# A change to a kernel

A Trainium2 kernel in Tile. Each change is traced through the code before it is run; then its result is given, and at the end why.

## The inputs

From the reference program:

~~~python
D_MODEL = 2048
BATCH = 1
SEQ = 256
DEPTH = 1
D_MIX = D_MODEL
ATTN_WIDTH = D_MIX // 2
SSM_WIDTH = D_MIX - ATTN_WIDTH
DIFF_HEAD_DIM = 64
N_DIFF_HEADS = ATTN_WIDTH // (2 * DIFF_HEAD_DIM)
SSM_GROUP = 16
N_SSM_GROUPS = SSM_WIDTH // SSM_GROUP
SSM_STATE = 64
D_FF = ((8 * D_MODEL) // 3 + 255) // 256 * 256
Q_BLOCK = 128
DT_MIN = 1e-3
DT_MAX = 1e-1
LN_EPS = 1e-5
RMS_EPS = 1e-5
DEEPNORM_ALPHA = (2 * DEPTH) ** 0.25
DEEPNORM_BETA = (8 * DEPTH) ** -0.25
FFN_RES_WEIGHT = 0.5
N_SUBLAYERS = 3
IN_COLS = 3 * ATTN_WIDTH + SSM_WIDTH
kernel_name = 'hymba_style_diffattn_s5_macaron_deepnorm_adaln'
~~~

The reference program's inputs, by name, type and shape:

~~~text
x: float32 [1, 256, 2048]
c: float32 [1, 2048]
w_cond: float32 [1, 2048, 18432]
b_cond: float32 [1, 18432]
ffn1_w1: float32 [1, 2048, 5632]
ffn1_w3: float32 [1, 2048, 5632]
ffn1_w2: float32 [1, 5632, 2048]
w_in: float32 [1, 2048, 4096]
lambda_q1: float32 [1, 64]
lambda_k1: float32 [1, 64]
lambda_q2: float32 [1, 64]
lambda_k2: float32 [1, 64]
subln_g: float32 [1, 128]
ssm_a_re: float32 [1, 64, 64]
ssm_a_im: float32 [1, 64, 64]
ssm_log_dt: float32 [1, 64]
ssm_b_re: float32 [1, 64, 64, 16]
ssm_b_im: float32 [1, 64, 64, 16]
ssm_c_re: float32 [1, 64, 16, 64]
ssm_c_im: float32 [1, 64, 16, 64]
ssm_d: float32 [1, 1024]
glu_w: float32 [1, 1024, 1024]
glu_b: float32 [1, 1024]
w_out: float32 [1, 2048, 2048]
ffn2_w1: float32 [1, 2048, 5632]
ffn2_w3: float32 [1, 2048, 5632]
ffn2_w2: float32 [1, 5632, 2048]
ln_g: float32 [1, 3, 2048]
ln_b: float32 [1, 3, 2048]
~~~

## The kernel

This version passes the check below. Parts that the changes do not touch are left out, as marked.

~~~python
import math
from contextlib import ExitStack
import numpy as np
import concourse.bass as bass
import concourse.tile as tile
from concourse import mybir
from concourse.masks import make_identity
F32 = mybir.dt.float32
F32R = mybir.dt.float32r
I32 = mybir.dt.int32
AF = mybir.ActivationFunctionType
ALU = mybir.AluOpType
AX = mybir.AxisListType
D = 2048
T = 256
F = 5632
NK = D // 128
NF = F // 128
ALPHA = 2.0 ** 0.25
EPS = 1e-5
LAMBDA_INIT = 0.8 - 0.6 * math.exp(0.0)
PIECES = ((0, 16), (16, 16), (32, 12))
NH = 8
NG = 32
NSLAB = 12
GVB = 4
CH = 1024
# ... lines 28 to 34 stand in the diff
R_MX = (0.6, 1.0)
R_F2 = (1.0, 0.4)
R_SW = 72
AFF = (1, 66)
O_AT = (61, 69)
H_AT = 21
AV_AT = (57, 65)
S5_AT = 17
S5_STEP = 4
LOAD_X = 222
Z_AT = (230, 234)
MAGIC = 12582912.0
NEG = -1.0e30
class Later:
    def __init__(self, engine):
        self.engine, self.ops = engine, []
    def __getattr__(self, name):
        def call(out, *a, **k):
# ... lines 53 to 55 left out
            self.ops.append((0.07 + n / 960.0, lambda: getattr(self.engine, name)(out, *a, **k)))
# ... lines 57 to 60 left out
class Job:
    def __init__(self, mm, src, post=None, hold=False):
        self.mm, self.src, self.hold = mm, src, hold
        self.pre, self.post = [], [post] if post else []
def tile_layer(tc, A, out):
    nc = tc.nc
    V, S, PE, SP, GP = nc.vector, nc.scalar, nc.tensor, nc.sync, nc.gpsimd
    with ExitStack() as ctx:
        sb = ctx.enter_context(tc.tile_pool(name="sb", bufs=1))
        ring = ctx.enter_context(tc.tile_pool(name="ring", bufs=2))
# ... lines 71 to 75 left out
        def psum():
            return psp.tile([128, 512], F32, tag="ps", name="ps")
        def slab(name, dt=F32):
            return sb.tile([128, D], dt, tag="slab", name=name, bufs=NSLAB)
        def small(shape, name, bufs=2, dt=F32, tag=None):
            return tmp.tile(shape, dt, tag=tag or name, name=name, bufs=bufs)
        def w1(shape, name):
            return small(shape, name, 5, tag="w1")
        def w2(shape, name):
            return small(shape, name, 3, tag="w2")
# ... lines 86 to 94 left out
        ones = sb.tile([128, 1], F32, tag="ones", name="ones")
        V.memset(ones, 1.0)
# ... lines 97 to 101 left out
        shapes = dict(cT=(NK,), bcT=(9, NK), lngT=(3, NK), lnbT=(3, NK), s5a=(3, NG), s5d=(8,), glub=(8,), sublng=(1,))
        sizes = {k: int(np.prod(v)) for k, v in shapes.items()}
        cst = sb.tile([128, sum(sizes.values())], F32, tag="cst", name="cst")
        SP.dma_start(cst, A["cst"])
        view, o = {}, 0
        for k, v in shapes.items():
            x = cst[:, o:o + sizes[k]]
            view[k] = x.rearrange("p (a b) -> p a b", a=v[0]) if len(v) == 2 else x
            o += sizes[k]
        cT, bcT, lngT, lnbT, s5a, s5d, glub, sublng = (view[k] for k in shapes)
        lamv = w1([128, 4, 64], "lamv")
        SP.dma_start(lamv, A["lamv"].rearrange("(o a) b -> o a b", o=1).to_broadcast([128, 4, 64]))
        sc = sb.tile([128, NK], F32, tag="sc", name="sc")
        S.activation(sc, cT, AF.Silu)
        lam = sb.tile([128, 1], F32, tag="lam", name="lam")
        growD = dram.tile([3, D], F32, tag="growD", name="growD")
        scrA = dram.tile([8, 128, 1024], F32, tag="scrA", name="scrA")
        scrB = dram.tile([8, 128, D], F32, tag="scrB", name="scrB")
        KD = dram.tile([8, 128, 128], F32, tag="KD", name="KD")
        sD = dram.tile([1024, 4, 64], F32, tag="sD", name="sD")
# ... lines 122 to 133 stand in the diff
                rows = A["w_cond"][kt * 128:(kt + 1) * 128]
                if kind == "p":
                    SP.dma_start(t.rearrange("p (b x) -> p b x", b=2), rows[:, blk * D:(blk + 2) * D]
                                 .rearrange("p (b q x) -> p b q x", b=2, q=4)[:, :, i, :])
                else:
                    SP.dma_start(t, rows[:, blk * D + i * 1024:blk * D + (i + 1) * 1024])
                gv_tiles[n] = t
                gv_n["load"] += 1
        def gv_step():
            n = gv_n["done"]
            gv_load(n + GVB)
# ... lines 145 to 164 stand in the diff
                def finish():
                    p, gs, bt = P.pop("p"), GS[blk][:, ks], BT[blk][:, ks]
                    V.scalar_tensor_tensor(out=gs, in0=p[:, 4:8], scalar=1.0, in1=bcT[:, blk + 1, ks],
                                           op0=ALU.add, op1=ALU.add)
                    if blk == 0:
                        V.tensor_tensor(bt, p[:, 0:4], bcT[:, blk, ks], op=ALU.add)
                    else:
                        sub = blk // 3 - 1
                        V.tensor_tensor(bt, lnbT[:, sub, ks], gs, op=ALU.mult)
                        V.tensor_tensor(bt, bt, bcT[:, blk, ks], op=ALU.add)
                        V.tensor_tensor(bt, bt, p[:, 0:4], op=ALU.add)
                        V.tensor_tensor(gs, gs, lngT[:, sub, ks], op=ALU.mult)
                    st["ready", blk, i] = True
                    if ("xT", blk, i) in st:
                        modulate(blk, i)
# ... lines 180 to 182 left out
            sub = blk // 3
            def gate(q):
                def go():
                    p = psum()[0:1, :]
                    PE.matmul(p, ones, a[:, (q % 2) * 512:(q % 2 + 1) * 512], start=True, stop=False,
                              skip_group_check=True)
                    for j in range(4):
                        PE.matmul(p[:, j * 128:(j + 1) * 128], bcT[:, blk, 4 * q + j:4 * q + j + 1], ident,
                                  start=False, stop=j == 3, skip_group_check=True)
                    g = w2([1, 512], "grow")
                    V.tensor_scalar(g, p, 1.0, 1.0 if sub == 1 else 0.5, op0=ALU.add, op1=ALU.mult)
                    GP.dma_start(growD[sub:sub + 1, q * 512:(q + 1) * 512], g)
                    if q == 3:
                        st["ready", blk] = True
# ... lines 197 to 199 left out
        def modulate(blk, q):
            x = st.pop(("xT", blk, q))
            for k in range(4 * q, 4 * q + 4):
                put(kx(st["U"][0], k), kx(st["U"][1], k), x[:, (k % 4) * T:(k % 4 + 1) * T],
                    GS[blk][:, k:k + 1], BT[blk][:, k:k + 1], k % 2)
        pending = []
        def gv_later(n, f):
            pending.append(f)
# ... lines 208 to 211 left out
            stream.later(n, go)
        def gv_until(*key):
            while key not in st:
                if pending:
                    pending.pop(0)()
                else:
                    gv_step()
        def drain():
            st["gv_credit"] += st["gv_rate"]
            while st["gv_credit"] >= 1.0:
                st["gv_credit"] -= 1.0
                if gv_n["done"] < len(gv_order):
                    gv_step()
            st["s5_credit"] = min(st["s5_credit"], st["s5_rate"]) + st["s5_rate"]
            while bg5 and st["s5_credit"] > 0.0:
                cost, f = bg5.pop(0)
                f()
                st["s5_credit"] -= cost
        def drain_s5():
            while bg5:
                bg5.pop(0)[1]()
# ... lines 233 to 237 left out
        def pslab(name):
            return st["ph"].tile([128, D], F32, tag="pslab", name=name)
        def vexp(V, o, x, take, n=NG):
# ... lines 241 to 285 left out
        def cmul(V, ore, oim, ar, ai, br, bi, t1, t2, conj_im=False):
# ... lines 287 to 295 left out
        def s5_prep():
# ... lines 297 to 300 left out
            dt, mag, cs, sn, lr, li, kr, ki, u, v, r4, c4, s4, q1, q2, q3, q4 = (p2() for _ in range(17))
            W = {}
# ... lines 303 to 343 left out
            def quarter(q):
                def load():
# ... lines 346 to 348 left out
            def quarter_ops(q):
                g0 = 8 * q
                def go():
                    B = [v3(W["f"][1][:, 1280:1792], i) for i in range(4)]
# ... lines 353 to 366 left out
            def pads(b):
                def go():
                    X = W["X"][b % 2].rearrange("p (r g j e h) -> p r g j e h", r=2, g=4, j=4, e=2)
# ... lines 370 to 381 left out
            def mats(b):
                def go():
                    X, Fb, est = W["X"][b % 2], W["f"][b % 2], W["est"]
                    for r in range(2):
# ... lines 386 to 389 left out
                        S.copy(est[:, r * 512:(r + 1) * 512], p)
                    S.dma_start(scrA[b, :, 0:1024], est)
                    S.dma_start(scrB[b, :, 0:1280], Fb[:, 0:1280])
                    pk = psum()
                    for g in range(4):
                        for r in range(2):
                            PE.matmul(pk[32 * g:32 * g + 32, 0:128],
# ... lines 397 to 399 left out
                    ks = small([128, 128], "ks", 2)
                    S.copy(ks, pk[:, 0:128])
# ... lines 402 to 404 left out
            def tables(hf):
                g0 = 16 * hf
                def go():
                    if hf == 0:
                        for k in ("a", "b", "f", "X", "est", "dI", "c0"):
                            W.pop(k)
                        W["cs"], W["rt"] = slab("tabc"), slab("tabr")
                    x = W["cs"].rearrange("p (r g c) -> p r g c", r=2, c=64)
# ... lines 413 to 428 left out
                    def store():
                        d = scrB[4 * hf:4 * hf + 4, :, 1280:2048].rearrange("b p (r x) -> p b r x", r=3)
                        for r in range(3):
                            src = W["cs"][:, r * 1024:(r + 1) * 1024] if r < 2 else W["rt"][:, 0:1024]
                            GP.dma_start(d[:, :, r, :], src.rearrange("p (b x) -> p b x", b=4))
                        if hf == 1:
                            W.clear()
# ... lines 436 to 444 left out
                if q < 3:
                    rest += [(0.1, quarter(q + 1)), wait(4.0)]
            rest += [(0.0, tables(0)), wait(3.0), (0.0, tables(1))]
            return first, rest
        def lam_prep():
            pr = w1([128, 2, 64], "lampr")
            V.tensor_tensor(pr, lamv[:, 0:4:2, :], lamv[:, 1:4:2, :], op=ALU.mult)
            sm, ex = small([128, 2], "lams", 1), small([128, 2], "lame", 1)
            V.tensor_reduce(sm, pr, axis=AX.X, op=ALU.add)
            vexp(V, ex, sm, cells(w1([128, 256], "lamc")), 2)
            V.tensor_tensor(lam, ex[:, 0:1], ex[:, 1:2], op=ALU.subtract)
            V.tensor_scalar(lam, lam, LAMBDA_INIT, None, op0=ALU.add)
        class Stream:
            def __init__(self):
# ... lines 459 to 465 stand in the diff
                self.q += jobs
            def load_to(self, k):
                while self.ld < min(k, len(self.q), self.limit):
                    t = ring.tile([128, CH], F32, tag="raw", name="raw", bufs=RAW)
                    src = self.q[self.ld].src
# ... lines 471 to 492 stand in the diff
                    for f in self.due.pop(self.done, []):
                        f()
                    self.done += 1
                    if not j.hold:
                        self.split_to(self.done + AHEAD)
                        drain()
            def flush(self):
                while self.due:
                    for f in self.due.pop(min(self.due)):
                        f()
        stream = Stream()
        def pairs(name):
            return [slab(name + "h", F32R) for _ in range(2)], [slab(name + "l", F32R) for _ in range(2)]
        def kx(tiles, k, t0=0, t1=T):
            return tiles[k // 8][:, (k % 8) * T + t0:(k % 8) * T + t1]
        def put(hi, lo, src, scale, bias, on_act=0):
            f = w1([128, T], "uf")
            S.activation(f, src, AF.Identity, scale=scale, bias=bias)
            if on_act:
                S.copy(hi, f)
            else:
                V.tensor_copy(hi, f)
            V.tensor_tensor(lo, f, hi.bitcast(F32), op=ALU.subtract)
        mid = {}
        def between(k):
            if k in mid:
                mid.pop(k)()
        def form_a(p, hi, lo, UH, UL, k0, first, last):
            for k in range(8):
                w = hi[:, k * 128:(k + 1) * 128]
                PE.matmul(p, w, kx(UH, k0 + k), start=first and k == 0, stop=False)
                PE.matmul(p, w, kx(UL, k0 + k), start=False, stop=False)
            for k in range(8):
                PE.matmul(p, lo[:, k * 128:(k + 1) * 128], kx(UH, k0 + k), start=False, stop=last and k == 7)
        def form_b1(p, hi, lo, AH, AL, k0, t, first, last, c0=0, c1=512):
            ts = slice(t * 128, t * 128 + 128)
            p = p[:, 0:c1 - c0]
            for i in range(2):
                w = hi[:, i * 512 + c0:i * 512 + c1]
                PE.matmul(p, kx(AH, k0 + i, ts.start, ts.stop), w, start=first and i == 0, stop=False, skip_group_check=True)
                PE.matmul(p, kx(AL, k0 + i, ts.start, ts.stop), w, start=False, stop=False, skip_group_check=True)
            for i in range(2):
                PE.matmul(p, kx(AH, k0 + i, ts.start, ts.stop), lo[:, i * 512 + c0:i * 512 + c1],
                          start=False, stop=last and i == 1, skip_group_check=True)
        def form_b(pd, hi, lo, AH, AL, k0, first, last):
            for t, p in enumerate(pd):
                if isinstance(p, tuple):
                    for i in range(2):
                        form_b1(p[i], hi, lo, AH, AL, k0, t, first, last, 256 * i, 256 * i + 256)
                else:
                    form_b1(p, hi, lo, AH, AL, k0, t, first, last)
        def last_block(B, ops, db, sub):
            held = []
            def mk(k0, first, last, src):
                def mm(hi, lo):
                    form_b1(B["pd"][0], hi, lo, *ops(), k0, 0, first, last)
                    held.append((hi, lo, k0))
                    if not last:
                        return
                    residual(0, db, B["pd"][0])
                    ln_token(sub, 0)
                    for j, p in enumerate(B["pd"][1]):
# ... lines 555 to 561 stand in the diff
                return Job(mm, src, hold=True)
            return mk
# ... lines 564 to 582 stand in the diff
            V.bn_aggr(mv, st["st"][t])
            ve, rs = small([128, 1], "ve"), small([128, 1], "rs")
            V.tensor_scalar(ve, mv[:, 1:2], EPS, None, op0=ALU.add)
            sd = small([128, 1], "sd1")
            S.activation(sd, ve, AF.Sqrt)
# ... lines 588 to 609 stand in the diff
            cs = slice(h * 1024, (h + 1) * 1024)
            for x, n in zip(st["gb"], ("lng", "lnb")):
                SP.dma_start(x[:, cs], A[n][sub:sub + 1, cs].to_broadcast([128, 1024]))
# ... lines 613 to 619 stand in the diff
                        ps[k2] = psum()
                    for i in range(2):
                        PE.transpose(ps[k2][:, i * 256 + t * 128:i * 256 + (t + 1) * 128],
                                     st["Y"][t][:, (2 * k2 + i) * 128:(2 * k2 + i + 1) * 128], ident)
                    if t == 1:
                        then(k2, ps[k2])
        def turn_mod(blk):
            def then(k2, p):
                for i in range(2):
                    k = 2 * k2 + i
                    put(kx(st["U"][0], k), kx(st["U"][1], k), p[:, i * T:(i + 1) * T],
                        GS[blk][:, k:k + 1], BT[blk][:, k:k + 1], i)
            return then
        def affine(t, q, last):
            def go():
                gb, bb = st["gb"]
                cs = slice(q * 1024, (q + 1) * 1024)
                Y = st["X"][t][:, cs]
                V.tensor_tensor(Y, Y, gb[:, cs], op=ALU.mult)
                def add():
                    V.tensor_tensor(Y, Y, bb[:, cs], op=ALU.add)
                    if last:
                        st.pop("gb")
# ... lines 643 to 657 stand in the diff
                    if first and ms[0] == 0:
                        B["ko", f] = psum()
                    for a, x in enumerate(ms):
                        p = B["ko", f][:, x * 256:(x + 1) * 256]
                        for k in range(n):
                            between(k0 + k)
                            w = hi[:, (a * n + k) * 128:(a * n + k + 1) * 128]
                            PE.matmul(p, w, kx(st["U"][0], k0 + k), start=first and k == 0 and x == 0, stop=False,
                                      skip_group_check=True)
                            PE.matmul(p, w, kx(st["U"][1], k0 + k), start=False, stop=False, skip_group_check=True)
                    for a, x in enumerate(ms):
                        p = B["ko", f][:, x * 256:(x + 1) * 256]
                        for k in range(n):
                            PE.matmul(p, lo[:, (a * n + k) * 128:(a * n + k + 1) * 128], kx(st["U"][0], k0 + k),
# ... lines 672 to 690 stand in the diff
                else:
                    src = w13[f, m, :, k0 * 128:k1 * 128]
                return Job(mm, src, post if m != 0 else None)
            def up_post(p, slot):
                if slot == 0:
                    st["H"] = pairs("H")
                s, h = w1([128, T], "sg"), w1([128, T], "h")
                hh, hl = kx(st["H"][0], slot), kx(st["H"][1], slot)
                S.activation(s, p[:, 0:256], AF.Silu)
                def mul():
                    V.tensor_tensor(h, s, p[:, 256:512], op=ALU.mult)
                    stream.later(1, hi)
                def hi():
                    S.copy(hh, h)
                    stream.later(1, lo)
                def lo():
                    V.tensor_tensor(hl, h, hh.bitcast(F32), op=ALU.subtract)
                stream.later(1, mul)
            def mk_up(ft, m, h, slot):
                def mm(hi, lo):
                    if m == 0 and h == 0:
                        B["ps"] = psum()
                    form_a(B["ps"][:, m * 256:(m + 1) * 256], hi, lo, *st["U"], 8 * h, h == 0, h == 1)
                def post():
                    up_post(B["ps"], slot)
                return Job(mm, halves(w13[ft, m], h), post if m and h else None)
            def mk_down(pi, db, c, nch, f):
                def mm(hi, lo):
                    if c == 0:
                        B["pd"] = [psum(), (psum(), psum()) if pi == 2 and db == 3 else psum()]
                    form_b(B["pd"], hi, lo, *st["H"], c * 2, c == 0, c == nch - 1)
                def post():
                    cs = slice(db * 512, (db + 1) * 512)
                    if pi == 0 and db == 0:
                        st["Y"] = [slab("Y"), slab("Y")]
                    for t in range(2):
                        p, y = B["pd"][t], st["Y"][t][:, cs]
                        if pi == 0:
                            S.copy(y, p)
                        elif pi == 1:
                            V.tensor_tensor(y, p, y, op=ALU.add)
                        else:
                            residual(t, db, p)
                src = halves(w2[db, f // 4], f // 2 % 2)
                if pi == 2 and db == 3:
                    B["n"] = nch
                    if c >= nch - 4:
                        return tail(c * 2, c == 0, c == nch - 1, src)
                return Job(mm, src, post if c == nch - 1 else None)
            def load_gate():
                gv_until("ready", blk + 2)
                st["G"] = pslab("G")
                GP.dma_start(st["G"], growD[blk // 3:blk // 3 + 1, :].to_broadcast([128, D]))
            def z(t):
                def go():
                    Y, X = st["Y"][t], st["X"][t]
                    V.tensor_tensor(Y, Y, st["G"], op=ALU.mult)
                    stream.later(1, lambda: V.scalar_tensor_tensor(out=Y, in0=X, scalar=ALPHA, in1=Y,
                                                                   op0=ALU.mult, op1=ALU.add))
                    if t == 1:
# ... lines 751 to 766 stand in the diff
            jobs[LOAD_X + 4].post.append(load_gate)
            for t in range(2):
                jobs[Z_AT[t]].post.append(z(t))
            return jobs
        def mixer():
            jobs = []
            M = {}
            def chain(*fs):
                def go(i=0):
                    if fs[i]:
                        fs[i]()
                    if i + 1 < len(fs):
                        stream.later(1, lambda: go(i + 1))
                return go
            def mk_s(t, hf):
                def mm(hi, lo):
                    if hf == 0 and t % 2 == 0:
                        M["ps", t // 2] = psum()
                    M["pt"] = p = M["ps", t // 2][:, (t % 2) * T:(t % 2 + 1) * T]
                    for k in range(8):
                        between(8 * hf + k)
                        w = hi[:, k * 128:(k + 1) * 128]
                        PE.matmul(p, w, kx(st["U"][0], 8 * hf + k), start=hf == 0 and k == 0 and t % 2 == 0,
                                  stop=False, skip_group_check=True)
                        PE.matmul(p, w, kx(st["U"][1], 8 * hf + k), start=False, stop=False, skip_group_check=True)
                    for k in range(8):
                        PE.matmul(p, lo[:, k * 128:(k + 1) * 128], kx(st["U"][0], 8 * hf + k), start=False,
                                  stop=hf == 1 and k == 7, skip_group_check=True)
                def post():
                    s = w1([128, 4, 64], "sT")
                    S.copy(s, M["pt"].rearrange("p (c i) -> p i c", i=4))
                    if t % 2:
                        M.pop(("ps", t // 2))
                    S.dma_start(sD[t * 128:(t + 1) * 128], s)
                    if t % 4 == 3:
                        h = t // 4
                        if h == 0:
                            M["U4"] = slab("U4")
# ... lines 805 to 809 left out
                return Job(mm, halves(A["win_a"][t], hf), post if hf else None)
            def mk_qk(h, which, hf):
                def mm(hi, lo):
                    if hf == 0:
                        M["ps"] = psum()
                    form_a(M["ps"][:, 0:256], hi, lo, *st["U"], 8 * hf, hf == 0, hf == 1)
                def post():
                    if h == 0:
                        M[which] = slab(which)
                    S.copy(M[which][:, h * T:(h + 1) * T], M["ps"][:, 0:256])
                return Job(mm, halves(A["win_a"][8 + 2 * h + (which == "k")], hf), post if hf else None)
            def mk_v(db, c):
                def mm(hi, lo):
                    if c == 0:
                        M["pd"] = [psum(), psum()]
                    form_b(M["pd"], hi, lo, *st["U"], c * 2, c == 0, c == 7)
                def post():
                    if db == 0:
                        M["v"] = slab("v")
                    for t in range(2):
                        S.copy(M["v"][:, t * 1024 + db * 512:t * 1024 + (db + 1) * 512], M["pd"][t])
                return Job(mm, halves(A["win_v"][db, c // 2], c % 2), post if c == 7 else None)
# ... lines 832 to 845 left out
            def s5_batch(b):
                X = {}
# ... lines 848 to 915 left out
            def g_hi(i):
                def go():
                    if i == 0:
                        M["gh"], M["gl"] = [slab("gh", F32R)], [slab("gl", F32R)]
                    cs = slice(i * 1024, (i + 1) * 1024)
                    S.copy(M["gh"][0][:, cs], M["g"][:, cs])
                return go
            def g_lo(i):
                def go():
                    cs = slice(i * 1024, (i + 1) * 1024)
                    V.tensor_tensor(M["gl"][0][:, cs], M["g"][:, cs], M["gh"][0][:, cs].bitcast(F32), op=ALU.subtract)
                return go
            def head(h):
                X = {}
                parts = (slice(0, 128), slice(128, 384))
# ... lines 931 to 961 left out
                def scale():
# ... lines 963 to 1000 left out
                    V.tensor_scalar(X["ve"], M["ssq"][:, 2 * h0:2 * h1], 1.0 / 128.0, EPS, op0=ALU.mult, op1=ALU.add)
# ... lines 1002 to 1008 left out
            def o_norm(h0, h1, base):
                def go():
                    rs = M["rs", base]
# ... lines 1012 to 1016 left out
            def o_turn(h0, h1):
                def go():
# ... lines 1019 to 1026 left out
                    if h1 == NH:
                        M.pop("v")
                return go
            def mk_glu(j):
                def mm(hi, lo):
                    M["ps"] = psum()
                    form_a(M["ps"][:, 0:256], hi, lo, M["gh"], M["gl"], 0, True, True)
                def post():
                    s, h = w1([128, T], "sg"), w1([128, T], "h")
                    if j == 0:
                        M["AH"], M["AL"] = pairs("A")
                    hh, hl = kx(M["AH"], 8 + j), kx(M["AL"], 8 + j)
                    S.activation(s, M["ps"][:, 0:256], AF.Sigmoid, bias=glub[:, j:j + 1])
                    stream.later(1, lambda: V.tensor_tensor(h, s, M["g"][:, j * T:(j + 1) * T], op=ALU.mult))
                    stream.later(2, lambda: S.copy(hh, h))
                    stream.later(3, lambda: V.tensor_tensor(hl, h, hh.bitcast(F32), op=ALU.subtract))
                return Job(mm, halves(A["gluw"][j // 2], j % 2), post)
# ... lines 1044 to 1046 left out
            def mk_o(db, i):
                c = order[i]
                def mm(hi, lo):
                    if i == 0:
                        M["pd"] = [psum(), (psum(), psum()) if db == 3 else psum()]
                    form_b(M["pd"], hi, lo, M["AH"], M["AL"], c * 2, i == 0, i == 7)
                def post():
                    for t in range(2):
                        residual(t, db, M["pd"][t])
                src = halves(A["wout"][db, c // 2], c % 2)
                if db == 3 and i >= 4:
                    return tail(c * 2, False, i == 7, src)
                return Job(mm, src, post if i == 7 else None)
            def load_gate():
                gv_until("ready", 5)
                st["G"] = slab("G")
                GP.dma_start(st["G"], growD[1:2, :].to_broadcast([128, D]))
                st["Y"] = st.pop("X")
                for t in range(2):
                    S.mul(st["Y"][t], st["Y"][t], ALPHA)
            def start_U():
                st.pop("U")
            g08 = small([128, 1], "g08", 1)
            V.tensor_scalar(g08, sublng, 1.0 - LAMBDA_INIT, None, op0=ALU.mult)
            jobs += [mk_s(t, hf) for hf in range(2) for t in range(8)]
            for h in range(NH):
                jobs += [mk_qk(h, w, hf) for w in "qk" for hf in range(2)]
            jobs += [mk_v(db, c) for db in range(2) for c in range(8)]
            jobs += [mk_glu(j) for j in range(8)]
            jobs += [mk_o(db, c) for db in range(4) for c in range(8)]
            for b in range(8):
                if b < 2:
                    jobs[8 + b].pre.append(s5_load(b))
                jobs[S5_AT + S5_STEP * b].pre.append(s5_batch(b))
            e = S5_AT + S5_STEP * 7 + 6
            jobs[e].post.append(load_y)
            jobs[e + 2].post.append(chain(*(gelu(range(2 * i, 2 * i + 2)) for i in range(4)), g_hi(0), g_lo(0), g_hi(1), g_lo(1)))
            for h in range(NH):
                weigh, av = head(h)
                jobs[H_AT + 4 * h].pre.append(weigh)
                jobs[AV_AT[h // 4] + h % 4].pre.append(av)
            jobs[64].post.append(start_U)
            jobs[O_AT[0]].post.append(chain(*o_scale(0, 4), o_norm(0, 4, 0), None, o_turn(0, 2), o_turn(2, 4)))
            jobs[O_AT[1]].post.append(chain(*o_scale(4, 8), o_norm(4, 6, 4), o_norm(6, 8, 4), o_turn(4, 6), None, o_turn(6, 8)))
            jobs[76].post.append(load_gate)
# ... lines 1092 to 1100 stand in the diff
        xT = [slab("xT"), slab("xT")]
        def load_xT(q):
            st["xT", 0, q] = x = xT[q // 2][:, (q % 2) * 1024:(q % 2 + 1) * 1024]
# ... lines 1104 to 1110 stand in the diff
            for h in range(2):
                stream.later(j + 4 * h, lambda h=h: load_affine(sub, new, h))
# ... lines 1113 to 1131 stand in the diff
        def load_x(t, h):
            def go():
                if t == h == 0:
                    st["X"] = [slab("X"), slab("X")]
                cs = slice(h * 1024, (h + 1) * 1024)
                SP.dma_start(st["X"][t][:, cs], A["x"][t * 128:(t + 1) * 128, cs])
            return go
        for i in range(4):
# ... lines 1140 to 1146 stand in the diff
        st["X"] = st["Y"]
        st["U"] = pairs("U")
        turn(range(2), turn_mod(3))
        mid[2] = lambda: turn((2,), turn_mod(3))
        mid[4] = lambda: turn((3,), turn_mod(3))
        for i in range(4):
            stream.later(1 + i, lambda i=i: turn((4 + i,), turn_mod(3)))
        affines(0, slab, AFF[0])
        new_stats()
        st["gv_rate"] = R_MX[0]
        stream.run(R_SW)
        st["gv_rate"] = R_MX[1]
        stream.run(104 - R_SW)
        stream.flush()
# ... lines 1161 to 1163 left out
        st["X"] = st["Y"]
        st["U"] = pairs("U")
        xT = slab("xT")
        def kept(k2, p):
            q = k2 // 2
            S.copy(xT[:, (k2 % 4) * 512:(k2 % 4 + 1) * 512], p)
            if k2 % 2:
                st["xT", 6, q] = xT[:, (q % 2) * 1024:(q % 2 + 1) * 1024]
# ... lines 1172 to 1176 left out
        for i in range(4):
            stream.later(2 + i, lambda i=i: turn((4 + i,), kept))
        affines(1, pslab, AFF[1])
        new_stats()
        st["gv_rate"] = R_F2[0]
        stream.run(32)
        st["gv_rate"] = R_F2[1]
        stream.run(len(parts[2]) - 32 - 24)
        for h in range(2):
            stream.later(2 + 4 * h, lambda h=h: load_affine(2, slab, h))
        stream.run(24)
        stream.flush()
def layout(inp):
# ... lines 1190 to 1193 left out
    o["xT"] = x.T.reshape(NK, 128, T).transpose(1, 0, 2)
    o["cT"] = a["c"][0].reshape(NK, 128).T
    o["w_cond"] = a["w_cond"][0]
    o["bcT"] = a["b_cond"][0].reshape(9, NK, 128).transpose(2, 0, 1)
    o["lng"], o["lnb"] = a["ln_g"][0], a["ln_b"][0]
    o["lngT"] = a["ln_g"][0].reshape(3, NK, 128).transpose(2, 0, 1)
    o["lnbT"] = a["ln_b"][0].reshape(3, NK, 128).transpose(2, 0, 1)
    for i in (1, 2):
        up = [a[f"ffn{i}_w{j}"][0].reshape(NK, 128, NF, 128).transpose(2, 1, 0, 3) for j in (1, 3)]
        o[f"f{i}w13"] = np.stack(up, 1).reshape(NF, 2, 128, D)
        o[f"f{i}w2"] = (a[f"ffn{i}_w2"][0].reshape(NF // 4, 4, 128, 4, 512).transpose(3, 0, 2, 1, 4)
                        .reshape(4, NF // 4, 128, D))
    def cols(w):
        return w.reshape(-1, 128, w.shape[1] // 128, 128).transpose(2, 1, 0, 3)
    def blocks(w):
        return (w.reshape(-1, 4, 128, w.shape[1] // 512, 512).transpose(3, 0, 2, 1, 4)
                .reshape(w.shape[1] // 512, -1, 128, D))
    w = a["w_in"][0]
    q, k, s = (cols(w[:, i:i + 1024]) for i in (0, 1024, 3072))
    o["win_a"] = np.concatenate([s, np.stack([q, k], 1).reshape(16, 128, NK, 128)]).reshape(24, 128, D)
# ... lines 1214 to 1242 left out
~~~

## The check

Each version is built for the chip and then run in the instruction-level simulator with its race detector on. The run must end, and the outputs must be finite and agree with the reference within bounds. A version can fail by a data race, a semaphore race, a deadlock, NaN or inf, wrong values, a read of memory that it has not written, or a refusal by the build. The simulator fills memory that was never written with NaN and refuses most reads of bytes that still belong to an earlier tile. Tile gives a tile its slot at its first write; tiles of one tag take their slots in the order in which the code first writes them, while other ready work may be reordered; a deadlock over slots is found when the kernel is built.

## Change 1, to the kernel above

~~~diff
--- before.py
+++ after.py
@@ -28,7 +28,9 @@
 DL = 2
 RAW = 4
 AHEAD = 4
-KOP = (0, 4, 8, 12)
+KEEP = ((16, 17, 18, 19), (0, 4, 8, 12))
+KPE = 10
+G0 = 0.9
 UNITS = ([("p", 0, q) for q in range(4)] + [("g", 2, h) for h in range(2)] + [("p", 3, q) for q in range(4)]
          + [("g", 5, h) for h in range(2)] + [("p", 6, q) for q in range(4)] + [("g", 8, h) for h in range(2)])
 R_F1 = (0.5, 0.95, 0.5)
@@ -122,12 +124,12 @@
         yD = dram.tile([1024, 4, 64], F32, tag="yD", name="yD")
         st = {"gv_rate": 0.0, "s5_rate": 0.0, "gv_credit": 0.0, "s5_credit": 0.0}
         gv_order = [(u, kt) for u in UNITS for kt in range(NK)]
-        gv_tiles, gv_n = {}, {"load": 0, "done": 0}
+        gv_tiles, gv_n = {}, {"load": 0, "done": 0, "cap": NK}
         bg5 = []
         GS = {b: small([128, NK], f"gs{b}", 1) for b in (0, 3, 6)}
         BT = {b: small([128, NK], f"bt{b}", 1) for b in (0, 3, 6)}
         def gv_load(k):
-            while gv_n["load"] < min(k, len(gv_order)):
+            while gv_n["load"] < min(k, len(gv_order), gv_n["cap"]):
                 n = gv_n["load"]
                 (kind, blk, i), kt = gv_order[n]
                 t = gvp.tile([128, 1024], F32, tag="gv", name="gv", bufs=GVB)
@@ -145,20 +147,40 @@
             gv_n["done"] += 1
             t = gv_tiles.pop(n)
             u, kt = gv_order[n]
+            w = 1024
+            if n < NK and kt >= KPE:
+                w = 512
+                if kt == KPE:
+                    st["p0"] = psum()
+                for j in range(4, 8):
+                    PE.matmul(st["p0"][:, j:j + 1], t[:, j * 128:(j + 1) * 128], sc[:, kt:kt + 1],
+                              start=kt == KPE and j == 4, stop=False, skip_group_check=True)
+                if kt == NK - 2:
+                    first_sum(range(4, 8))
             if kt == 0:
                 st["acc"] = gvp.tile([128, 1024], F32, tag="acc", name="acc")
                 V.tensor_scalar(st["acc"], t, sc[:, 0:1], None, op0=ALU.mult)
                 return
-            V.scalar_tensor_tensor(out=st["acc"], in0=t, scalar=sc[:, kt:kt + 1], in1=st["acc"],
-                                   op0=ALU.mult, op1=ALU.add)
+            a = st["acc"][:, 0:w]
+            V.scalar_tensor_tensor(out=a, in0=t[:, 0:w], scalar=sc[:, kt:kt + 1], in1=a, op0=ALU.mult, op1=ALU.add)
             if kt == NK - 1:
                 gv_end(u, st.pop("acc"))
+        def first_sum(js):
+            for j in js:
+                PE.matmul(st["p0"][:, j:j + 1], st["acc"][:, j * 128:(j + 1) * 128], ones, start=False, stop=j == 3,
+                          skip_group_check=True)
         def gv_end(u, a):
             kind, blk, i = u
             if kind == "p":
                 ks = slice(4 * i, 4 * i + 4)
                 P = {}
                 def total():
+                    if (blk, i) == (0, 0):
+                        st["acc"] = a
+                        first_sum(range(4))
+                        P["p"] = st.pop("p0")
+                        st.pop("acc")
+                        return
                     P["p"] = psum()
                     for j in range(8):
                         PE.matmul(P["p"][:, j:j + 1], a[:, j * 128:(j + 1) * 128], ones, start=True, stop=True)
@@ -459,7 +481,7 @@
                 self.jobs, self.q, self.raws, self.parts = [], [], {}, {}
                 self.ld = self.sp = self.done = 0
                 self.limit = 10 ** 6
-                self.due = {}
+                self.due, self.owed = {}, []
             def later(self, n, f):
                 self.due.setdefault(self.done + n, []).append(f)
             def add(self, jobs):
@@ -471,22 +493,29 @@
                     SP.dma_start(t if len(src.shape) == 2 else t.rearrange("p (a b) -> p a b", a=src.shape[1]), src)
                     self.raws[self.ld] = t
                     self.ld += 1
-            def split_to(self, k):
+            def split_to(self, k, whole=True):
                 while self.sp < min(k, len(self.q), self.limit):
                     self.load_to(self.sp + 1)
                     raw = self.raws.pop(self.sp)
                     hi = ring.tile([128, CH], F32R, tag="hi", name="hi", bufs=AHEAD)
                     lo = ring.tile([128, CH], F32R, tag="lo", name="lo", bufs=AHEAD)
                     S.copy(hi, raw)
-                    V.tensor_tensor(lo, raw, hi.bitcast(F32), op=ALU.subtract)
+                    self.owed.append((lo, raw, hi))
+                    if whole:
+                        self.pay()
                     self.parts[self.sp] = (hi, lo)
                     self.sp += 1
                     self.load_to(self.sp + RAW)
+            def pay(self):
+                for lo, raw, hi in self.owed:
+                    V.tensor_tensor(lo, raw, hi.bitcast(F32), op=ALU.subtract)
+                self.owed.clear()
             def run(self, n):
                 for _ in range(n):
                     j = self.q[self.done]
                     for f in j.pre:
                         f()
+                    self.pay()
                     j.mm(*self.parts.pop(self.done))
                     for f in j.post:
                         f()
@@ -555,7 +584,7 @@
                         for i, (h, l, k) in enumerate(held):
                             form_b1(p, h, l, *ops(), k, 1, False, i == len(held) - 1, 256 * j, 256 * j + 256)
                         if j == 1:
-                            stream.split_to(stream.done + 2)
+                            stream.split_to(stream.done + 2, False)
                         residual(1, db, p, 256 * j, 256 * j + 256)
                     held.clear()
                     ln_token(sub, 1)
@@ -564,19 +593,19 @@
         def halves(w, h):
             return w[:, h * CH:(h + 1) * CH]
         def newton(o, sd, ve, q):
+            V.tensor_scalar(ve, ve, -0.5, None, op0=ALU.mult)
             V.reciprocal(o, sd)
             V.tensor_tensor(q, o, o, op=ALU.mult)
             V.tensor_tensor(q, q, ve, op=ALU.mult)
-            V.tensor_scalar(q, q, -0.5, 1.5, op0=ALU.mult, op1=ALU.add)
-            V.tensor_tensor(o, o, q, op=ALU.mult)
+            V.scalar_tensor_tensor(out=o, in0=q, scalar=1.5, in1=o, op0=ALU.add, op1=ALU.mult)
         def residual(t, db, p, c0=0, c1=512):
             cs = slice(db * 512 + c0, db * 512 + c1)
             Y = st["Y"][t]
             r = w2([128, 512], "r")[:, 0:c1 - c0]
             V.tensor_tensor(r, p[:, 0:c1 - c0], st["G"][:, cs], op=ALU.mult)
             V.tensor_tensor(Y[:, cs], r, Y[:, cs], op=ALU.add)
-            if c1 == 512:
-                V.bn_stats(st["st"][t][:, db, :], Y[:, db * 512:(db + 1) * 512])
+            for c in range(cs.start, cs.stop, 256):
+                V.bn_stats(st["st"][t][:, c // 256, :], Y[:, c:c + 256])
         def ln_token(sub, t):
             Y = st["Y"][t]
             mv = small([128, 2], "mv")
@@ -588,22 +617,27 @@
             newton(rs, sd, ve, small([128, 1], "q1"))
             if sub == 2:
                 gb, bb = st["gb"]
-                for q in range(2):
-                    cs = slice(q * 1024, (q + 1) * 1024)
+                w = 512 if t else 1024
+                for c in range(0, D, w):
+                    cs = slice(c, c + w)
                     V.scalar_tensor_tensor(out=Y[:, cs], in0=Y[:, cs], scalar=mv[:, 0:1], in1=gb[:, cs],
                                            op0=ALU.subtract, op1=ALU.mult)
                     V.scalar_tensor_tensor(out=Y[:, cs], in0=Y[:, cs], scalar=rs, in1=bb[:, cs],
                                            op0=ALU.mult, op1=ALU.add)
                     SP.dma_start(out[t * 128:(t + 1) * 128, cs], Y[:, cs])
                 return
+            if t == 0:
+                nm = small([128, 1], "nm")
+                V.scalar_tensor_tensor(out=nm, in0=mv[:, 0:1], scalar=-1.0, in1=rs, op0=ALU.mult, op1=ALU.mult)
             def normalise(q):
                 cs = slice(q * 512, (q + 1) * 512)
-                V.tensor_scalar(Y[:, cs], Y[:, cs], mv[:, 0:1], rs, op0=ALU.subtract, op1=ALU.mult)
-            for q in range(4):
-                if t and q:
-                    st["norm", q] = lambda q=q: normalise(q)
+                if t == 0:
+                    S.activation(Y[:, cs], Y[:, cs], AF.Identity, scale=rs, bias=nm)
                 else:
-                    normalise(q)
+                    V.tensor_scalar(Y[:, cs], Y[:, cs], mv[:, 0:1], rs, op0=ALU.subtract, op1=ALU.mult)
+            normalise(0)
+            for q in range(1, 4):
+                st["norm", q, t] = lambda q=q: normalise(q)
         def load_affine(sub, new, h):
             if h == 0:
                 st["gb"] = new("gb"), new("bb")
@@ -613,7 +647,8 @@
         def turn(ks, then):
             ps = {}
             for k2 in ks:
-                st.pop(("norm", k2 // 2), lambda: None)()
+                for t in range(2):
+                    st.pop(("norm", k2 // 2, t), lambda: None)()
             for t in range(2):
                 for k2 in ks:
                     if t == 0:
@@ -643,15 +678,15 @@
                 stream.later(1, add)
             return go
         def new_stats():
-            st["st"] = [small([128, 4, 6], f"st{t}", 1) for t in range(2)]
-        def ffn(w13, w2, blk, PASSES):
+            st["st"] = [small([128, 8, 6], f"st{t}", 1) for t in range(2)]
+        def ffn(w13, w2, blk, passes, tiles, kept):
             jobs = []
             B = {}
             def mk_ko(i, f, m):
-                k0, k1 = PASSES[i]
-                keep = f in KOP
+                k0, k1 = passes[i]
+                keep = f in kept
                 first = i == 0 or not keep
-                last = i == len(PASSES) - 1 or not keep
+                last = i == len(passes) - 1 or not keep
                 n = k1 - k0
                 def mm(hi, lo):
                     ms = (0, 1) if m is None else (m,)
@@ -672,19 +707,19 @@
                                       start=False, stop=last and k == n - 1, skip_group_check=True)
                 def post():
                     if keep:
-                        if i == len(PASSES) - 1:
+                        if i == len(passes) - 1 and f < 16:
                             up_post(B["ko", f], f)
                         return
                     p = B["ko", f]
-                    n = [x for x in range(16) if x not in KOP].index(f)
+                    n = [x for x in range(tiles) if x not in kept].index(f)
                     if i == 0 and n % 4 == 0:
-                        B["sum", n // 4] = slab("kosum") if n // 4 == 2 else pslab("kosum")
+                        B["sum", n // 4] = pslab("kosum") if n // 4 < 2 else slab("kosum")
                     a = B["sum", n // 4][:, n % 4 * 512:(n % 4 + 1) * 512]
                     if i == 0:
                         S.copy(a, p)
                     else:
                         V.tensor_tensor(a, p, a, op=ALU.add)
-                    if i == len(PASSES) - 1:
+                    if i == len(passes) - 1:
                         stream.later(1, lambda: up_post(a, f))
                 if m is None:
                     src = w13[f, :, :, k0 * 128:k1 * 128].rearrange("m p x -> p m x")
@@ -751,16 +786,20 @@
                         st.pop("X")
                 return go
             tail = last_block(B, lambda: st["H"], 3, blk // 3)
-            for i, (k0, k1) in enumerate(PASSES):
+            for i, (k0, k1) in enumerate(passes):
                 n = len(jobs)
-                for f in range(16):
+                for f in range(tiles):
                     jobs += [mk_ko(i, f, m) for m in ((None,) if k1 - k0 == 4 else (0, 1))]
                 jobs[n].pre.append(lambda k0=k0, k1=k1: [gv_until("ready", blk, q) for q in range(k0 // 4, k1 // 4)])
             for pi, (f0, nf) in enumerate(PIECES):
-                for s in range(16 if pi == 0 else 0, nf):
+                n = len(jobs)
+                for s in range(max(0, min(tiles - f0, nf)), nf):
                     for m in range(2):
                         for h in range(2):
                             jobs.append(mk_up(f0 + s, m, h, s))
+                if pi == 1:
+                    for s in range(tiles - f0):
+                        jobs[n + s].post.append(lambda s=s: stream.later(0, lambda: up_post(B["ko", 16 + s], s)))
                 for db in range(4):
                     for c in range(nf // 2):
                         jobs.append(mk_down(pi, db, c, nf // 2, f0 + 2 * c))
@@ -1092,9 +1131,8 @@
             return jobs
         open_phase("ph0")
         fill, rest = s5_prep()
-        lam_prep()
-        parts = [ffn(A["f1w13"], A["f1w2"], 0, [(4 * q, 4 * q + 4) for q in range(4)]), mixer(),
-                 ffn(A["f2w13"], A["f2w2"], 6, [(0, 8), (8, 16)])]
+        parts = [ffn(A["f1w13"], A["f1w2"], 0, [(4 * q, 4 * q + 4) for q in range(4)], 20, KEEP[0]), mixer(),
+                 ffn(A["f2w13"], A["f2w2"], 6, [(0, 8), (8, 16)], 16, KEEP[1])]
         for p in parts:
             stream.add(p)
         st["U"] = pairs("U")
@@ -1104,7 +1142,7 @@
             SP.dma_start(x.rearrange("p (k t) -> p k t", t=T), A["xT"][:, 4 * q:4 * q + 4, :])
         def steps(n):
             for _ in range(n):
-                if gv_n["done"] % NK == 8 and gv_n["done"] < 64:
+                if gv_n["done"] % NK == 8 and NK < gv_n["done"] < 64:
                     load_xT(gv_n["done"] // NK)
                 gv_step()
         def affines(sub, new, j):
@@ -1113,19 +1151,22 @@
                 for t in range(2):
                     stream.later(j + 4 * h + 3 + 2 * t, affine(t, h, h and t))
         stream.limit = 0
-        steps(NK)
-        stream.limit = 10 ** 6
-        stream.load_to(RAW)
+        for n in range(NK):
+            gv_step()
+            if n + GVB == NK:
+                load_xT(0)
+                stream.limit = 10 ** 6
+                stream.load_to(RAW)
+        stream.split_to(1, False)
         stream.flush()
-        steps(2)
+        gv_n["cap"] = len(gv_order)
+        stream.pay()
         stream.split_to(AHEAD)
-        for i in range(64):
-            n = 18 + (i + 1) * 14 // 12 if i < 12 else 32 + i - 11
-            n = min(n, 64)
+        for i in range(80):
+            n = min(64, NK + math.ceil((i + 1) * G0))
             stream.q[i].post.append(lambda n=n: steps(n - gv_n["done"]))
-        stream.run(48)
-        xT.clear()
-        stream.run(16)
+        stream.q[2].post.append(lam_prep)
+        stream.run(80)
         bg5.extend(fill)
         bg5.extend(rest)
         new_stats()
@@ -1140,7 +1181,7 @@
             stream.q[LOAD_X + i].post.append(load_x(i // 2, i % 2))
         st["gv_rate"], st["s5_rate"] = R_F1[:2]
         stream.q[LOAD_X].post.insert(0, lambda: (drain_s5(), st.update(gv_rate=R_F1[2])))
-        stream.run(len(parts[0]) - 64)
+        stream.run(len(parts[0]) - 80)
         stream.flush()
         gv_until("ready", 3, 3)
         open_phase("ph1")
~~~

### Trace

1. The diff in order, touches only.
 - Constants: `KOP` becomes `KEEP`, with four tiles for each ffn; `KPE = 10`, `G0 = 0.9`.
 - `gv_load`: a cap. `gv_step`/`first_sum`/`total`: the first unit's upper half goes to PE from kt 10, in bank `st["p0"]`.
 - Stream: `owed`, `split_to(k, whole)`, `pay`; tags raw, hi, lo.
 - `last_block`: split with `False`.
 - `newton`: `ve` rewritten in place. `residual`: `bn_stats` on 256 columns, `st` now `[128, 8, 6]`.
 - `ln_token`/`turn`: token tile 0 is normalised on ScalarE with `nm`, q 1 to 3 deferred; output tail in 512s.
 - `ffn`: `tiles`, `kept`; tiles 16 to 19 stay in PSUM through the first down piece; a fourth `kosum`.
 - Driver: `lam_prep` moves to job 2, `xT.clear()` goes, 80 opening jobs.

2. First gv unit. kt 0 to 9 accumulate all 1024 columns into `acc`. For kt 10 to 15, `w = 512`, and PE adds `t[:, j*128:(j+1)*128].T @ sc[:, kt]` for j 4 to 7, which is the missing half's contribution. At kt 14, `first_sum(range(4, 8))` adds `acc` columns 512 to 1023. Were those final? Their last write is kt 9, so yes. `total` adds j 0 to 3. Each column gets all 16 contributions once.

3. The bits of `p0`. Only kt 10, j 4 has `start`. The Trainium skill's PSUM page says such a matmul clears the bits over the whole 2 KiB bank in the quadrants written. The output spans 128 partitions, so j 5 to 7 and later j 0 to 3 find clear bits and overwrite on first touch, then add. No second start hits the bank. PE may write PSUM and reads SBUF operands `t`, `sc`, `acc`, `ones`, all F32 and written earlier. Closed.

4. Does `total` disturb `st["acc"]`? It sets the key and pops it. If unit 1 had begun, its accumulator would vanish. The driver ends the 16 steps, then calls `stream.flush()`, which empties `due` before any `steps`. The left-out part of `gv_later` ends in `stream.later(n, go)`, so flush reaches it. Unit 1 starts only in job 0's post.

5. gv loads. The cap of 16 holds until after the flush; steps 12 to 15 use tiles already loaded. Step 16 then asks for 20, loading 16 to 19 in four slots. At n = 12, `load_xT(0)` precedes the finish that needs `st["xT", 0, 0]`.
 Later xT loads occur in `steps` at done 24, 40, 56. Could `gv_until` step past one? After job 19 done is 16 + 18 = 34, after job 39 it is 52, after job 59 it is 64. The pres at jobs 20, 40, 60 need 32, 48, 64, so they run no gv step. No xT load is skipped.

6. `split_to(1, False)`: `S.copy(hi, raw0)`, the subtraction owed, then `load_to(5)` asks for raw 4 while raw 0 still has a future reader. Is this a slot cycle? The subtraction depends on raw 0, hi 0 and a free lo slot, none of which depends on raw 4. `stream.pay()` emits it; the load then gets its slot.

7. The same at a block's end. For ffn1, L = 263; job 259, the last without hold, split through 263. `split_to(265, False)` handles index 264 and requests raw 268, blocked on the owed subtraction. Steps in ffn1: 64 + 180 × 0.5 = 154, short of the 160 that `gv_until("ready", 3, 3)` wants, so six gv steps now run here, with new SP loads ahead of the owed vector op in code order. In strict code order on every queue, raw 268 would block the gv load, that would block VectorE, and the subtraction would never come. But the gv loads use another tag and depend on no raw tile, so they are ready work that may go ahead. The dependence graph has no cycle. This is the tightest place of the change.
 Each `lo` is written before its read: `self.pay()` stands before `j.mm(*self.parts.pop(self.done))`.

8. ffn job counts. ffn1: 4 × 20 = 80, down 32 gives 112, up (16 − 4) × 4 = 48 gives 160, down 32 gives 192, up 48 gives 240, down 24 gives 264. Earlier: 64 + 32 + 64 + 32 + 48 + 24 = 264. `LOAD_X` and `Z_AT` still point at the same jobs. ffn2 has `tiles` 16: start s is 0 in piece 1, and the ko-post loop is empty.

9. Kept tiles. f 0 to 15 map to n 0 to 15, sums 0 to 3. Tiles 16 to 19 accumulate over four passes in one bank each, with one start at pass 0, x = 0. Their `up_post` is at jobs 112 to 115 with slots 0 to 3, by `later(0, ...)`; `run` calls posts before `self.due.pop(self.done, [])`, so it runs in the same trip. Slot 0 makes the new H at 112, after piece 0's last down job 111; slot 4 first comes at 115. All 16 slots are filled before job 160, apart from short deferred writes whose three steps finish by about job 162. Are those too late? f = 31 posts at job 159: mul at 160, hi at 161, lo at 162. The down job at 160 reads slots 0 and 1; slot 15 is read at job 167. Good.

10. PSUM slots. Piece 0 down has four kept banks, two `pd`, and at most one `mats` bank at a time: no more than seven tiles live in code order. The pool's `bufs` is in left-out lines; eight is the hardware's bank count. After `pd` is copied, the next pair takes freed slots. No excess is visible.

11. Slabs, limit 12. Opening: xT 2, U 4, sums 2. H comes at about job 61, after xT's last read by then: U 4, sums 2, H 4 = 10. Y arrives at 87, after the sums' last reader near 77. Tables: U, H, Y, tab = 12. At 222 `drain_s5` precedes X: again 12. Does dropping `xT.clear()` hold slots? Releases depend on accessors, and `B["sum", 2]` was never dropped in a passing count that already reached 12, so Python references do not decide it.

12. `lam_prep` at job 2 keeps `lamv` in one of five w1 slots. Slots come from a free pool, so the four `uf` tiles of modulation rotate in the others, and lampr and lamc have room. `lam` is read only in the mixer.

13. Norms. `nm = -mean * rs`, so `rs*Y + nm` equals the old result. q 0 is immediate; q 1 to 3 for both t are popped in `turn` before its transposes. Mixer: norms 2 and 3 pop at offsets 1 and 3; the affines of columns 0 to 1023 are at 4 and 6, the rest at 8 and 10. mv, rs and nm need at most two live tiles each. SBUF growth is a few hundred bytes.

14. `newton`: `(q + 1.5) * o` with q = −0.5·ve·o² is the old formula. At the layer norm `sd` is taken first. The attention caller is in left-out lines, so no later use of its `ve` can be shown. `bn_stats` indices: db 3 gives 6 and 7; halves write one each, all eight before `bn_aggr`, with equal counts.

15. Nothing traced fails. The riskiest access is the deferred `lo` with the raw load ahead of it in step 7, closed for data by `self.pay()` before `j.mm` and for slots by the absence of any path from raw 268 back to its subtraction. Residual risk lies in the bank count and unseen callers. The forecast is a pass.

Verdict before the run: it passes the check (chance of passing: 77 in 100).

### Result

The version deadlocked.

~~~text
DeadlockException: Deadlock detected!
Tile raw_9085 (needed by I-9086, InstDMACopy from kernel.py::493) is waiting for a slot of tag 'raw' (without tag= or offset=, a tile's tag is its name) of pool 'ring' (bufs=4); all of that tag's slots are held by raw_8898, raw_8926, raw_8956, raw_8980.
If the tiles on a line above must be live at the same time, raise bufs= for their tag or give some of them another tag.
  line 1280, in kernel: with tile.TileContext(nc) as tc:
~~~

## Trying a fix

Step 7 set out this chain, then dismissed it. `raw_9085`, awaited by `I-9086`, is likely its raw 268; `raw_8898`, `raw_8926`, `raw_8956` and `raw_8980` are then raws 264 to 267. The repair must request a raw tile only after the owed subtraction that frees its slot.

~~~diff
--- before.py
+++ after.py
@@ -506,9 +506,11 @@
                     self.parts[self.sp] = (hi, lo)
                     self.sp += 1
-                    self.load_to(self.sp + RAW)
+                    if whole:
+                        self.load_to(self.sp + RAW)
             def pay(self):
                 for lo, raw, hi in self.owed:
                     V.tensor_tensor(lo, raw, hi.bitcast(F32), op=ALU.subtract)
                 self.owed.clear()
+                self.load_to(self.sp + RAW)
             def run(self, n):
                 for _ in range(n):
~~~

After a partial split, `pay` now emits the subtraction first and the raw load second, at the opening and at both later block ends, so no load waits on vector work behind it. In whole splits the added call finds its tiles loaded already and the old load follows. No tile or byte is added. Deferring the load changes only its place. The remaining risk is a bank or slot fault that this deadlock hid, or a left-out caller. Chance of passing: 82 in 100.

The patched version passed the check.

The run confirms that requesting the raw tile after the owed subtraction removes the deadlock. It does not show which block end stopped the build, nor the chain through the gv loads, and the patched version was not run on a chip. The patch cures the fault: the deferred split stays. It gives up the raw load issued ahead of that subtraction. The two edits of the single hunk were tested together; the printed code shows no other place to mend.

## Why change 1 failed

With a fixed `bufs`, the last reader of a tile has to stand in the code before the load that takes its slot, wherever that reader can be queued behind work that itself waits behind that load. The rule comes from slots being reused in code order and released by their readers, and from `tc.manual_schedule()`, in a left-out line, which makes every engine issue its instructions in the order written. In the starting kernel `split_to` wrote each subtraction before `self.load_to(self.sp + RAW)`, which protected these lines.

On a chip. The build stops while the instructions are being ordered, so no program exists and nothing reaches a chip.

The trace in hindsight. Step 7 closed the case with "they are ready work that may go ahead". That work may be reordered was taken to mean that the builder always finds an order that escapes. It does not hold in this kernel, whose `tc.manual_schedule()` (a left-out line) keeps every engine in written order, and the step checked dependences only between data and slots.

The diff showed the risk, since it reversed the subtraction and the load for the owed case. Step 6 met the same reversal in the opening, but between that load and `stream.pay()` no printed line issues another SP load, so it was the milder place.

Step 15 ranked the right access as riskiest but repeated the closing argument; the 77 was too high for a chain already written down.

To carry over. When a change defers the last reader of a tile in a tag with fixed `bufs`, check that no later tile of that tag that needs its slot is first written before that reader in the code. If one is, and that reader is queued behind work that itself waits behind that write on its queue, reordering cannot break the cycle where `tc.manual_schedule()` fixes the order of both queues.
